# A change to a kernel

A Trainium2 kernel in raw Bass. Each change is traced through the code before it is run; then its result is given, and at the end why.

## The inputs

From the reference program:

~~~python
D_MODEL = 1024
BATCH = 1
SEQ = 512
DEPTH = 2
GRID_W = 64
CTX_LEN = 256
N_AB = (DEPTH + 1) // 2
N_C = DEPTH // 2
A_HEADS = 8
A_KV_HEADS = 2
A_HEAD_DIM = 64
A_WIDTH = A_HEADS * A_HEAD_DIM
A_KV_WIDTH = A_KV_HEADS * A_HEAD_DIM
WINDOW = 128
Q_BLOCK = WINDOW
ROPE_BASE = 10000.0
B_WIDTH = D_MODEL // 2
CONV_W = 3
AB_IN_WIDTH = 2 * A_WIDTH + 2 * A_KV_WIDTH + 4 * B_WIDTH
AB_OUT_WIDTH = A_WIDTH + B_WIDTH
C_HEADS = 8
C_KEY_DIM = 128
C_VAL_DIM = D_MODEL // C_HEADS
C_F_WIDTH = C_HEADS * C_KEY_DIM
C_I_WIDTH = C_HEADS * C_VAL_DIM
C_IN_WIDTH = 3 * C_F_WIDTH + 2 * C_I_WIDTH
CHUNK = 32
DEEPNORM_ALPHA = (2 * DEPTH) ** 0.25
DEEPNORM_BETA = (8 * DEPTH) ** -0.25
LN_EPS = 1e-5
RMS_EPS = 1e-6
N_EVEN = (DEPTH + 1) // 2
N_ODD = DEPTH // 2
HEAD_DIM = 64
ATT_HEADS = D_MODEL // (2 * HEAD_DIM)
ATT_WIDTH = ATT_HEADS * HEAD_DIM
ROPE_DIM = HEAD_DIM // 4
ROPE_THETA = 500000.0
DILATED_BRANCHES = ((128, 1), (512, 4), (2048, 16))
ATT_BLOCK = 128
NEG_INF = -1e30
def setup_inputs(seed=0):
    out = dict(first_inputs(seed))
    for name, value in second_inputs(seed + 1).items():
        if name != "x":
            out[name + "_2"] = value
    return out
def setup_inputs(seed=0):
    import zlib
    import numpy as np
    out = dict(_drawn_inputs(seed))
    spreads = {}
    factors = {'ctx': 3.771,
     'sink_ab': 64.0,
     'gnorm_c': 6.724,
     's5_a_re_2': 200.0,
     'rg_conv_b_2': 3.287,
     'rg_b_r_2': 62.602,
     'rg_b_i_2': 26.327,
     's5_a_im_2': 30.32,
     's5_log_dt_2': 36.08,
     's5_b_re_2': 42.248,
     's5_b_im_2': 40.176,
     's5_c_re_2': 41.632,
     's5_c_im_2': 40.872}
    for name, (base, spread) in spreads.items():
        noise = np.random.default_rng([zlib.crc32(name.encode()), seed]).standard_normal(out[name].shape)
        drawn = base * np.exp(spread * noise) if base else spread * noise
        out[name] = __import__('jax').numpy.asarray(drawn.astype(out[name].dtype))
    for name, factor in factors.items():
        out[name] = (out[name] * factor).astype(out[name].dtype)
    return out
~~~

## The kernel

This version passes the check below. Parts that the changes do not touch are left out, as marked.

~~~python
from contextlib import ExitStack
import numpy as np
import concourse.bass as bass
from concourse import mybir
F32 = mybir.dt.float32
U32 = mybir.dt.uint32
I32 = mybir.dt.int32
ALU = mybir.AluOpType
ACT = mybir.ActivationFunctionType
AX = mybir.AxisListType
P = 128
D = 1024
KD = D // P
L = 512
LC = 256
TL = L // P
TC = LC // P
LT = L + LC
HEADS = 8
DH = 64
AW = HEADS * DH
# ... lines 22 to 27 left out
WC = 256
WSLOTS = 3
HH = 2
# ... lines 31 to 33 left out
def table_layout():
# ... lines 35 to 37 left out
    at, out = 0, {}
# ... lines 39 to 100 left out
def program(nc, a, out, stop=99):
    lay, tw = table_layout()
    ctx = ExitStack()
    with ctx:
        sems = {}
        def sem(name):
            if name not in sems:
                sems[name] = ctx.enter_context(nc.semaphore(name))
            return sems[name]
# ... lines 110 to 116 left out
        def view(at, *dims, name="part"):
            made_views[0] += 1
            t = nc.alloc_sbuf_tensor_at(f"{name}{made_views[0]}", [P, *dims], F32, offset=base + 4 * at)
            return t[(slice(None),) * (1 + len(dims))]
# ... lines 121 to 124 left out
        IDENT, ONES = tab("ident"), tab("ones")
        VEC = view(take_words(256), 256, name="vectors")
        MOD = view(take_words(96), 2, 24, 2, name="mods")
# ... lines 128 to 131 left out
        GT = view(gt_at, 2, D, name="gate_rows")
# ... lines 133 to 135 left out
        HT = view(ht_at, KD, LT, name="acts")
# ... lines 137 to 143 left out
        filled = sem("psum_filled")
        emptied = {"v": sem("dve_emptied"), "a": sem("act_emptied")}
        units, order, by_engine = {}, [], {"v": 0, "a": 0}
# ... lines 147 to 150 left out
        released = []
        w = work
        AQ = view(w, 4, LT, name="a_q")
        AKV = view(w + 3072, 2, LT, name="a_kv")
        AY = view(w + 4608, KD, LT, name="a_y")
        AGA, AGB = AY[:, 0:4, :], AY[:, 4:8, :]
        AU = view(w + 10752, 4, LT + 4, name="a_u")
# ... lines 158 to 168 stand in the diff
        SC = view(w + 20752, KD, 32, name="silu_cond")
        PICK = tab("pick")
        assert w + 21008 <= 53100
        hg = [[view(w + 6144 * b + 1536 * k, HH, LT, name=("h_z", "h_t", "h_k", "h_p")[k]) for b in range(2)] for k in range(4)]
# ... lines 173 to 176 left out
        HSC = [view(at, TL * HH, P, name="h_scores") for at in (bc_at, w + 19456)]
# ... lines 178 to 184 left out
        assert w + 20480 <= 53100, free
        STEPS = [(hb, d) for hb in range(HEADS // HH) for d in range(2)]
        LAST = len(STEPS) - 1
        G_UNITS = [("g", c, part) for c in range(4) for part in range(2)]
        products = {}
        def c_slots(st):
            hb, d = STEPS[st]
            units = [("z", st + 1, part) for part in range(3)] if st + 1 < len(STEPS) else []
            if hb + 1 < HEADS // HH:
# ... lines 194 to 202 stand in the diff
        EU = view(w + 6144, 4, L, name="e_u")
        EPB = view(w + 8192, 2, L, name="e_probs")
        EPT = view(w + 9216, 2, L, name="e_probs_t")
        EOT = view(w + 10240, 2, AW, name="e_o")
# ... lines 207 to 301 left out
        def read_of(label):
            _, e, k = units[label]
            return emptied[e], k
        def product_filled(unit):
            return sem("products_filled"), products[unit] + 1
        def product_emptied(unit):
            return sem("products_emptied"), products[unit] + 1
        def product_bank(unit):
            return obank[products[unit] % 2]
        def fill_of(label):
            return filled, units[label][0] + 1
        def bank(label):
            return ring[units[label][0] % 3]
# ... lines 315 to 340 left out
        def cols(wap, c0, n=WC, k0=0, kt=KD):
            return [(0, n, wap[k0 * P:(k0 + kt) * P, c0:c0 + n].rearrange("(k p) n -> p k n", p=P))]
        AB_GATES = (("ga", 768), ("gb", 2816))
        AB_BETWEEN = (("bg", 1792), ("xb", 1280), ("cg", 2304))
# ... lines 345 to 369 stand in the diff
        for u, unit in enumerate(a_woven):
            place = min(A_PLACES - 1, A_PLACES * (2 * sum(a_costs[:u]) + a_costs[u]) // (2 * sum(a_costs)))
            AB_FILL.setdefault(2 * place, []).append(unit)
        mod_no = {}
        def att_blocks(kind, qt):
            if kind == "A":
                b = [(L, TL, None), (L + P, TL + 1, None)]
                if qt < TL:
                    if qt > 0:
                        b.append(((qt - 1) * P, qt - 1, tab("win_lo")))
                    b.append((qt * P, qt, None))
# ... lines 381 to 418 left out
        def _(pe):
            def take(label, engine):
                n = len(order)
                if n >= 3:
                    e, k = units[order[n - 3]][1:]
                    pe.wait_ge(emptied[e], k)
                by_engine[engine] += 1
                units[label] = (n, engine, by_engine[engine])
                order.append(label)
                return ring[n % 3]
            def chunk(pieces, kt=KD):
                n = len(chunks)
                s = n % WSLOTS
                chunks.append((pieces, kt))
                wcount[s] += 16 * len(pieces)
                pe.wait_ge(wload[s], wcount[s])
                return WR[:, s]
# ... lines 436 to 440 left out
            def gemm_f(name, wt, c0, n, ctx_on, eng, lat_on=True, pieces=None, lhs=None, rhs=HT):
                wv = chunk(pieces or cols(wt, c0, n))
# ... lines 443 to 543 left out
            def gemm_t(name, wt, c0, tiles, eng, act=HT, kts=(KD,)):
                groups = [g for g in (range(0, 4), range(4, 6)) if g.start < tiles]
                if len(kts) > 1:
                    ps = take(name + ".t0", eng)
                    k0 = 0
                    for ci, kt in enumerate(kts):
                        wv = chunk(cols(wt, c0, WC, k0, kt), kt)
# ... lines 551 to 562 left out
                wv = chunk(cols(wt, c0))
# ... lines 564 to 578 left out
            def mod_rows(l, j):
                mod_no[l, j] = len(chunks)
                wv = chunk(cols(a["w_ada"][l], j * WC))
                ps = take(f"mr{l}.{j}", "a")
                for k in range(KD):
                    q = 32 * (k % 4)
                    last = pe.matmul(ps[q:q + 32, 0:WC], SC[:, k, :], wv[:, k, :], start=k < 4, stop=k >= 4)
                last.then_inc(filled, 1)
                used_with_unit()
            def mod_turn(l, j):
                pe.wait_ge(*read_of(f"mr{l}.{j}"))
                ps = take(f"mod{l}.{j}", "a")
                for m in range(2):
                    last = pe.matmul(ps[:, 2 * m:2 * m + 2], MR[:, j % 2, m * P:(m + 1) * P], PICK, start=True, stop=True)
                last.then_inc(filled, 1)
            def mod_run(l, j0, j1):
                for j in range(j0, j1):
                    mod_rows(l, j)
# ... lines 597 to 610 stand in the diff
                    qt, place = divmod(i, HEADS)
                    h = HEAD[kind][place]
# ... lines 613 to 615 left out
                    elif what == "scores" and i % 2 == 0:
                        blocks = att_blocks(kind, qt)
                        both = [(take(f"{kind}s{i + x}", "a"), HEAD[kind][place + x]) for x in range(2)]
                        for b, (c0, _, mask) in enumerate(blocks):
# ... lines 620 to 650 left out
            pe.transpose(ps[:, 512:512 + 68], VR[0:68, 1, :], IDENT[0:68, 0:68]).then_inc(filled, 1)
# ... lines 652 to 654 left out
            mod_run(0, 0, 8)
            wab = a["w_in_ab"][0]
            def head_columns(at, c):
                return [(m * P + g * DH, DH, wab[:, at + (4 * g + 2 * c + m) * DH:at + (4 * g + 2 * c + m + 1) * DH]
                         .rearrange("(k p) n -> p k n", p=P)) for m in range(2) for g in range(2)]
            def head_rows(c):
                wt = a["w_out_ab"][0][:, c * WC:(c + 1) * WC]
                return [("rows", (64 * g, 64 * g + 64, 0, 4), wt[256 * g:256 * g + 256, :].rearrange("(k p) n -> p k n", p=DH)) for g in range(2)] + \
                    [("rows", (0, P, 4, KD), wt[AW:D, :].rearrange("(k p) n -> p k n", p=P))]
            for c in range(2):
# ... lines 665 to 673 stand in the diff
                ps = take(f"rope{c}", "v")
                for j, (src, i) in enumerate(tl):
                    last = pe.matmul(ps[:, j * L:(j + 1) * L], tab("rot_ax"), src[:, i, 0:L], start=True, stop=True)
# ... lines 677 to 689 stand in the diff
            def y_product(o, t, hi, lo):
                ts = slice(t * P, (t + 1) * P)
# ... lines 692 to 696 left out
            def y_unit(c, t):
                if t == 0:
                    parts_of["y", c] = split_chunk(f"y0.{c}", head_rows(c))
                ps = take(f"y0.{c}.{t}", "v")
                if c == 0:
                    pe.wait_ge(sem("y_lo"), t + 1)
                y_product(ps[:, 0:WC], t, *parts_of["y", c]).then_inc(filled, 1)
                if t == TL - 1:
# ... lines 705 to 717 stand in the diff
                    return
                nm, c, x, m = unit
                if x == 0 and m == 0:
                    parts_of[nm, c] = split_chunk(f"{nm}{c}", cols(wab, dict(AB_BETWEEN)[nm] + c * WC))
                hi, lo = parts_of[nm, c]
                t0, n = ((0, L), (L, LC))[x]
                ps = take(f"{nm}{c}.{x}{m}", "v")
# ... lines 725 to 744 left out
                last.then_inc(filled, 1)
                used_with_unit()
# ... lines 747 to 753 stand in the diff
            pe.wait_ge(*read_of("h1.3"))
            wc = a["w_in_c"][0]
# ... lines 756 to 789 stand in the diff
                ps = take(f"lv{st}.{i}", "v")
                W = HW[(7 * st + i) % 2]
# ... lines 792 to 806 left out
            def s5_rows():
# ... lines 808 to 810 left out
                pe.transpose(ps[:, 0:64], SROW[0:64, :], IDENT[0:64, 0:64]).then_inc(filled, 1)
            def turn_heads(hb, ps):
                pe.wait_ge(sem("c_y"), hb + 1)
                for j in range(HH):
                    for t in range(TL):
                        h = HH * hb + j
# ... lines 817 to 841 stand in the diff
                    for j, ch in enumerate(chs):
                        for h in range(HH):
                            o = (HH * j + h) * P
                            last = pe.transpose(ps[:, o:o + P], HZ[b][:, h, ch * P:(ch + 1) * P], IDENT)
# ... lines 846 to 851 left out
                for part, chs in enumerate((seq[0:4], seq[4:5])):
                    pe.wait_ge(*read_of(f"kt{st}.{part}"))
# ... lines 854 to 941 left out
            for c in range(2):
                wv = chunk(cols(we, 3 * AW + c * WC))
# ... lines 944 to 1097 left out
            for nm, wt in (("r", a["rg_w_r_2"][0]), ("i", a["rg_w_i_2"][0])):
                wv = chunk([(0, WC, wt.rearrange("h (k p) j -> p (h k) j", p=P))])
# ... lines 1100 to 1115 left out
        def _(sp):
# ... lines 1117 to 1122 left out
            for n, (pieces, kt) in enumerate(chunks):
                if n == 10:
                    sp.dma_start(TAB[:, TAB_FIRST:tw], a["tables"][:, TAB_FIRST:tw]).then_inc(sem("tables_in"), 16)
                if n >= WSLOTS:
                    sp.wait_ge(*released[n - WSLOTS])
# ... lines 1128 to 1135 left out
        def _(act):
# ... lines 1137 to 1143 left out
            def hi_upto(name):
                while made["a"] <= split_no[name]:
                    i = made["a"]
                    made["a"] += 1
                    slot, kt, w_hi, loaded, count_, by, done, _ = splits[i]
                    if by == "v":
                        continue
                    act.wait_ge(loaded, count_)
                    if i >= 2 and i != split_no["em1.0"]:
                        act.wait_ge(*released[split_chunks[i - 2]])
                    act.activation(w_hi[:, 0:kt, :], WR[:, slot, 0:kt, :], ACT.Copy).then_inc(done, 1)
# ... lines 1155 to 1164 left out
            for t in range(6):
                act.wait_ge(*fill_of(f"h0.{t}"))
                act.activation(HT[:, :, t * P:(t + 1) * P], bank(f"h0.{t}")[:, :].rearrange("p (k c) -> p k c", k=KD),
                               ACT.Copy).then_inc(emptied["a"], 1)
            def mod_row_copy(l, j):
                act.wait_ge(*fill_of(f"mr{l}.{j}"))
                if j >= 2:
                    act.wait_ge(*fill_of(f"mod{l}.{j - 2}"))
                act.activation(MR[:, j % 2, :], bank(f"mr{l}.{j}")[:, 0:WC], ACT.Copy).then_inc(emptied["a"], 1)
            def mod_columns(l, j):
                act.wait_ge(*fill_of(f"mod{l}.{j}"))
                for m in range(2):
                    g = 24 * l + 2 * j + m
                    ins = act.activation(MOD[:, l, 2 * j + m, :], bank(f"mod{l}.{j}")[:, 2 * m:2 * m + 2], ACT.Identity,
                                         bias=VEC[:, V_BADA + g:V_BADA + g + 1])
                ins.then_inc(emptied["a"], 1)
            def mod_run(l, j0, j1):
                for j in range(j0, j1):
                    mod_row_copy(l, j)
# ... lines 1184 to 1194 stand in the diff
            act.wait_ge(*fill_of("h0.5"))
            for i in range(2 * KD):
                t0, t1 = ((0, L), (L, LT))[i // KD]
                act.wait_ge(sem("h0_made"), i + 1)
                act.activation(H_HI[:, i % KD, t0:t1], HT[:, i % KD, t0:t1], ACT.Copy).then_inc(sem("h_hi"), 1)
            hi_upto("q1")
# ... lines 1201 to 1227 stand in the diff
                    qt, place = divmod(i, HEADS)
                    h = HEAD[kind][place]
# ... lines 1230 to 1232 left out
                    elif what == "scores":
# ... lines 1234 to 1249 left out
                    elif what == "turn" and i % 2 == 0:
# ... lines 1251 to 1255 left out
                        act.activation(PT[:, i % 2, 0:nb * P], ps[:, 0:nb * P], ACT.Copy).then_inc(emptied["a"], 1)
            def y_hi(qt):
                ts = slice(qt * P, (qt + 1) * P)
# ... lines 1259 to 1285 stand in the diff
            for unit in Y_AFTER:
                woven(unit)
# ... lines 1288 to 1290 left out
            def h1_tile(t):
                act.wait_ge(*fill_of(f"h1.{t}"))
                j = 0 if t < TL else 1
                for k in range(KD):
                    ins = act.activation(HT[:, k, t * P:(t + 1) * P], bank(f"h1.{t}")[:, k * P:(k + 1) * P], ACT.Identity,
                                         bias=MOD[:, 1, k, j:j + 1], scale=MOD[:, 1, 8 + k, j:j + 1])
                ins.then_inc(emptied["a"], 1)
            hi_upto("yc0.2")
            ln_root(1, 0, 4)
# ... lines 1300 to 1306 stand in the diff
            act.dma_start(GN, a["gnorm_c"][0].rearrange("(p o) -> p o", o=1)).then_inc(sem("gn_in"), 16)
            def take_product(unit):
                kind, k, part = unit
                act.wait_ge(*product_filled(unit))
                ps = product_bank(unit)
                two = ps[:, :].rearrange("p (t c) -> p t c", t=2)
                if kind == "z" and part < 2:
                    ins = act.activation(HZ[k % 2][:, part, 0:L], ps[:, 0:L], ACT.Copy)
                elif kind == "z":
                    ins = act.activation(HZ[k % 2][:, :, L:LT], two, ACT.Copy)
                elif kind == "q":
                    ins = act.activation(HQ[k % 2][:, part, :], ps[:, 0:L], ACT.Silu)
                elif kind == "i":
                    ins = act.activation(HI[k % 2][:, 2 * part:2 * part + 2, :], two, ACT.Copy)
                else:
                    if unit == G_UNITS[0]:
                        act.wait_ge(sem("hg_w"), 7 * (LAST - 1))
                    ins = act.activation(CG[k][:, 2 * part:2 * part + 2, :], two, ACT.Silu)
                ins.then_inc(sem("products_emptied"), 1)
            DEC = [SM[:, 128 + 12 * b:140 + 12 * b] for b in range(2)]
            def log1p_exp(st):
# ... lines 1328 to 1330 left out
                act.activation(t[:, :, :], t[:, :, :], ACT.Ln, bias=ONES[:, 0:1]).then_inc(sem("hg_ln"), 1)
# ... lines 1332 to 1360 left out
            def s5_row_loads():
                act.wait_ge(*read_of(f"lv{LAST - 1}.6"))
# ... lines 1363 to 1367 left out
            def heads_hi(hb):
                act.wait_ge(*fill_of(f"cy{hb}"))
# ... lines 1370 to 1397 stand in the diff
                    act.wait_ge(*fill_of(f"kt{st}.{part}"))
                    act.activation(HKT[part][:, :, :], bank(f"kt{st}.{part}")[:, 0:n * P].rearrange("p (h c) -> p h c", h=n),
                                   ACT.Copy).then_inc(emptied["a"], 1)
                level_exp(7 * st + 2)
                between(0)
                if st == LAST:
# ... lines 1404 to 1425 left out
            act.wait_ge(*fill_of(f"oi{LAST}"))
# ... lines 1427 to 1433 left out
            for k, nm in enumerate(("re", "im")):
                act.dma_start(SCRAW[k], a[f"s5_c_{nm}_2"][0].rearrange("(i g) c p -> (g c) i p", i=4)).then_inc(sem("s5_c_in"), 16)
                act.dma_start(SBRAW[k], a[f"s5_b_{nm}_2"][0].rearrange("(j g) p c -> (g p) j c", g=2)).then_inc(sem("s5_b_in"), 16)
# ... lines 1437 to 1478 left out
            def s5_weights(k):
                act.wait_ge(*fill_of(f"sw{k}1"))
                act.activation(SWT[k][:, 8:16, :], bank(f"sw{k}1")[:, :].rearrange("p (j c) -> p j c", j=8),
                               ACT.Copy).then_inc(emptied["a"], 1)
# ... lines 1483 to 1487 left out
            for c in range(2):
                act.wait_ge(*fill_of(f"eu{c}"))
                act.activation(U_TOK[:, 8 * c:8 * c + 8, :, :].rearrange("p j s c -> p s j c"),
                               bank(f"eu{c}")[:, :].rearrange("p (s j c) -> p s j c", s=CH, j=8), ACT.Copy).then_inc(emptied["a"], 1)
            for k in range(2):
                s5_weights(k)
            for k in range(2):
                act.activation(SBR4[k][:, :, :, :], SBB[k].unsqueeze(2).to_broadcast([P, PAIRS, CH, SC_]),
                               ACT.Copy).then_inc(sem("s5_rep"), 1)
# ... lines 1497 to 1504 left out
            def e_woven(unit):
                if unit[0] == "ev":
                    _, c, t = unit
                    act.wait_ge(*fill_of(f"ev{c}.{t}"))
                    act.activation(EV[:, t, c * WC:(c + 1) * WC], bank(f"ev{c}.{t}")[:, 0:WC], ACT.Copy).then_inc(emptied["a"], 1)
# ... lines 1510 to 1519 left out
            def y_hi_e(t):
# ... lines 1521 to 1524 left out
                act.activation(E_HI[:, :, ts], EY[:, :, ts], ACT.Copy).then_inc(sem("ey_hi"), 1)
# ... lines 1526 to 1542 left out
            def x_hi_parts(index):
                for t in range(TL):
                    ts = slice(t * P, (t + 1) * P)
                    act.wait_ge(*read_of(f"n{index + 2}.{t}"))
                    act.activation(X_HI[:, :, ts], NT[:, :, ts], ACT.Copy).then_inc(sem("x_hi"), 1)
            def ffn(l, n):
                x_hi_parts(2 * l)
                for step, (what, half, c) in enumerate(ffn_steps()):
                    if what == "pair":
# ... lines 1552 to 1558 left out
                        act.activation(F_HI[c - HALVES[half][0]][:, :, :], FSG[:, q % 2], ACT.Copy).then_inc(sem("f_hi"), 1)
                    else:
                        if half == 0:
                            for g in range(2):
                                act.wait_ge(*fill_of(f"fm{l}0{c}.{g}"))
                                act.activation(FX[:, 2 * g:2 * g + 2, c * 512:(c + 1) * 512],
                                               bank(f"fm{l}0{c}.{g}")[:, :].rearrange("p (t c) -> p t c", t=2), ACT.Copy).then_inc(emptied["a"], 1)
# ... lines 1566 to 1580 left out
            act.activation(SM[:, 216:224], SM[:, 216:224], ACT.Ln, bias=ONES[:, 0:1]).then_inc(sem("lam_ln"), 1)
            def gate(nm, h, dst, func, scale, bias):
                act.wait_ge(*fill_of(f"rg{nm}{h}"))
# ... lines 1584 to 1606 left out
            def out_hi(t):
                act.wait_ge(sem("rg_out"), t + 1)
                act.activation(R_HI[:, t, :], RM[:, t, :], ACT.Copy).then_inc(sem("rg_out_hi"), 1)
# ... lines 1610 to 1619 left out
            hi_upto("om1.0")
            for t in range(TL):
                out_squares(2, "om", 0, t, RJ)
            hi_upto("om1.1")
# ... lines 1624 to 1627 left out
        @block.vector
# ... lines 1629 to 1641 stand in the diff
                    ps = bank(f"{name}{t}")
                    j = 0 if t < TL else 1
                    for k in range(KD):
                        ins = dve.tensor_scalar(HT[:, k, t * P:(t + 1) * P], ps[:, k * P:(k + 1) * P], MOD[:, l, 8 + k, j:j + 1],
                                                MOD[:, l, k, j:j + 1], ALU.mult, ALU.add)
                    ins.then_inc(emptied["v"], 1)
            def join_part(label, c, t0, nt, tmp):
                dve.wait_ge(*fill_of(label))
                gate = GT[:, 0 if t0 < TL else 1, c * WC:(c + 1) * WC].unsqueeze(1).to_broadcast([P, nt, WC])
                xs = X[:, t0:t0 + nt, c * WC:(c + 1) * WC]
                ins = dve.tensor_tensor(tmp[:, 0:nt, :], bank(label)[:, 0:nt * WC].rearrange("p (t c) -> p t c", t=nt), gate, ALU.mult)
# ... lines 1653 to 1690 left out
            dve.wait_ge(*read_of("mod0.7"))
            for j, label, t0, t1 in ((0, "h0.3", 0, L), (1, "h0.5", L, LT)):
                dve.wait_ge(*read_of(label))
# ... lines 1694 to 1701 stand in the diff
            lat_u = lambda c: AU[:, 2 * c:2 * c + 2, 1:1 + L]
            ctx_u = lambda c: AU[:, 2 * c:2 * c + 2, L + 3:L + 3 + LC]
            def two(ps, n):
                return ps[:, 0:2 * n].rearrange("p (m t) -> p m t", m=2)
            cosb = lambda n: tab("cos_ax").unsqueeze(1).to_broadcast([P, n, L])
            sinb = lambda n: tab("sin_ax").unsqueeze(1).to_broadcast([P, n, L])
# ... lines 1708 to 1719 left out
            def conv_part(i, x):
                s0, n, d0 = ((0, L, 0), (L + 2, LC, L))[x]
                acc = ACV[:, i % 2, d0:d0 + n]
                wcol = lambda j: VEC[:, V_CONV + 4 * j + i:V_CONV + 4 * j + i + 1]
                link(dve.tensor_scalar(acc, AU[:, i, s0:s0 + n], wcol(0), None, ALU.mult))
                for j in (1, 2):
# ... lines 1726 to 1734 stand in the diff
                        dve.wait_ge(sem(f"x_again{c}"), 16)
                    join_part(f"y0.{c}.{t}", c, t, 1, ATMP)
                    return
                nm, c, x, m = unit
                i = 2 * c + m
                t0, n = ((0, L), (L, LC))[x]
                label = f"{nm}{c}.{x}{m}"
                if nm == "bg" and c == 0 and x == 0 and m == 0:
# ... lines 1743 to 1745 left out
                if nm == "bg":
                    ins = dve.tensor_tensor(AGB[:, i, t0:t0 + n], AGB[:, i, t0:t0 + n], ps, ALU.mult)
                else:
                    u = AU[:, i, 1:1 + L] if x == 0 else AU[:, i, L + 3:L + 3 + LC]
                    ins = dve.tensor_copy(u, ps) if nm == "xb" else dve.tensor_tensor(u, u, ps, ALU.mult)
# ... lines 1751 to 1757 stand in the diff
            def add_window(qt, scores):
                if qt >= TL:
# ... lines 1760 to 1764 left out
                elif qt == 0:
# ... lines 1766 to 1825 left out
            dve.wait_ge(sem("ctx_again"), 16)
# ... lines 1827 to 1834 stand in the diff
            QS = 128.0 ** -0.5
# ... lines 1836 to 1851 left out
                        dve.tensor_tensor_scan(HP[b][:, h, 0:L], tab("chunk"), HT_[b][:, h, 0:L], 0.0, ALU.mult, ALU.add)
                        last = dve.tensor_tensor_scan(HP[b][:, h, L:LT], tab("chunk", 0, LC), HT_[b][:, h, L:LT], 0.0, ALU.mult, ALU.add)
# ... lines 1854 to 1860 left out
                        dve.tensor_tensor_scan(HP[b][:, h, 1:L], HT_[b][:, h, 0:L - 1], tab("chunk", 1, L), 0.0, ALU.add, ALU.mult)
                        last = dve.tensor_tensor_scan(HP[b][:, h, L + 1:LT], HT_[b][:, h, L:LT - 1], tab("chunk", 1, LC), 0.0, ALU.add, ALU.mult)
# ... lines 1863 to 1968 left out
                dve.wait_ge(*read_of(f"cy{hb}"))
# ... lines 1970 to 1975 stand in the diff
                dve.wait_ge(*product_emptied(("q", hb, 1)))
# ... lines 1977 to 1998 left out
                else:
                    dve.wait_ge(sem("s5_dt_in"), 16)
                    dve.tensor_copy(SROW[32:48, :].rearrange("j (g p) -> j g p", g=2),
                                    SM[32:48, 240:242].unsqueeze(2).to_broadcast([16, 2, DH])).then_inc(sem("s5_dt_rows"), 1)
# ... lines 2003 to 2108 left out
            def scaled_diag(n, t, diag):
                dve.wait_ge(sem("x_roots"), 4 * (n - 1) + t + 1)
                link(dve.reciprocal(PRE_INV(t), PRE_INV(t)))
                dve.tensor_scalar(diag[:, t, :], IDENT, PRE_INV(t), None, ALU.mult).then_inc(sem("norm_diag"), 1)
            def normed(n, t, dst, v0):
                dve.wait_ge(*fill_of(f"n{n}.{t}"))
                dve.tensor_tensor(dst[:, :, t * P:(t + 1) * P], bank(f"n{n}.{t}")[:, :].rearrange("p (k c) -> p k c", k=KD),
                                  VEC[:, v0:v0 + 8].unsqueeze(2).to_broadcast([P, KD, P]), ALU.mult).then_inc(emptied["v"], 1)
# ... lines 2117 to 2316 left out
            def hi_upto(name):
                while made["v"] <= split_no[name]:
                    i = made["v"]
                    made["v"] += 1
                    slot, kt, w_hi, loaded, count_, by, done, _ = splits[i]
                    if by == "a":
                        continue
                    dve.wait_ge(loaded, count_)
                    dve.wait_ge(*released[split_chunks[i - 2]])
                    dve.tensor_copy(w_hi[:, 0:kt, :], WR[:, slot, 0:kt, :]).then_inc(done, 1)
# ... lines 2327 to 2329 left out
            def ffn(l, i, count):
# ... lines 2331 to 2335 left out
                at = 0
# ... lines 2337 to 2442 left out
        def _(pool):
# ... lines 2444 to 2463 left out
            for i in range(2 * KD):
                t0, t1 = ((0, L), (L, LT))[i // KD]
                pool.wait_ge(sem("h_hi"), i + 1)
                pool.tensor_tensor(H_LO[:, i % KD, t0:t1], HT[:, i % KD, t0:t1], H_HI[:, i % KD, t0:t1], ALU.subtract).then_inc(sem("h_lo"), 1)
            lo_upto("cg1")
            for qt in range(6):
# ... lines 2470 to 2474 left out
                pool.wait_ge(sem("y_hi"), qt + 1)
# ... lines 2476 to 2530 left out
            def x_lo_parts(index):
                for t in range(TL):
                    ts = slice(t * P, (t + 1) * P)
                    pool.wait_ge(sem("x_hi"), TL * index + t + 1)
                    pool.tensor_tensor(X_LO[:, :, ts], NT[:, :, ts], X_HI[:, :, ts], ALU.subtract).then_inc(sem("x_lo"), 1)
            def ffn(l):
# ... lines 2537 to 2543 left out
                at = 0
# ... lines 2545 to 2606 left out
~~~

## The check

Each version is built for the chip and then run in the instruction-level simulator with its race detector on. The run must end, and the outputs must be finite and agree with the reference within bounds. A version can fail by a data race, a semaphore race, a deadlock, NaN or inf, wrong values, a read of memory that it has not written, or a refusal by the build. The simulator fills memory that was never written with NaN and refuses most reads of bytes that still belong to an earlier tile.

## Change 1, to the kernel above

~~~diff
--- before.py
+++ after.py
@@ -158,11 +158,10 @@
         AVT = view(w + 13840, 6, P, name="a_v")
         APB = view(w + 14608, 2, 640, name="a_probs")
         APT = view(w + 15888, 2, 640, name="a_probs_t")
-        AOT = view(w + 17168, 2, AW, name="a_o")
         ACV = view(w + 18192, 2, LT, name="a_conv")
         ROT = view(w + 14608, 2, L, name="rot")
         TAB_FIRST = lay["pick"][1]
-        DG = view(w + 14608, KD, P, name="gate_diag_")
+        DG = view(w + 17168, KD, P, name="gate_diag_")
         VR = view(w, 2, P, name="vec_rows")
         MR = view(w + 19728, 2, WC, name="mod_rows_")
         ATMP = view(w + 20240, 2, WC, name="a_tmp")
@@ -194,9 +193,13 @@
                 units += [("iq"[d == 0], hb + 1, part) for part in range(2 if d == 0 else 3)]
             else:
                 units += G_UNITS[3:] if d else G_UNITS[:3]
-            places = range(8) if st == LAST else (0, 1, 2, 4, 7) if len(units) == 5 else (0, 1, 2, 3, 5, 7)
-            placed = dict(zip(places, units))
-            return [placed.get(i) for i in range(8)]
+            halves = [unit + (half,) for unit in units for half in range(2)]
+            if st == LAST:
+                share = (2, 2, 2, 2, 2, 0, 0, 0)
+            else:
+                share = (2, 2, 2, 1, 1, 1, 1, 0) if len(units) == 5 else (2, 2, 2, 1, 2, 1, 2, 0)
+            at = [sum(share[:i]) for i in range(9)]
+            return [halves[at[i]:at[i + 1]] for i in range(8)]
         EQK = view(w, 8, L, name="e_qk")
         EY = view(w + 16384, KD, L, name="e_y")
         EV = view(w + 4096, TL, AW, name="e_v")
@@ -345,25 +348,29 @@
         AB_UNITS = [(nm, c, x, m) for nm, _ in AB_BETWEEN for c in range(2) for x in range(2) for m in range(2)]
         Y_UNITS = [("y", c, t) for c in range(4) for t in range(TL)]
         Y_AFTER = Y_UNITS[-3:]
-        MOD_FIRST = 9
-        a_woven = []
+        MODS = [(0, j) for j in range(8, 12)] + [(1, j) for j in range(12)]
+        MODS_AHEAD, MODS_LATE = 5, 4
+        a_woven, mods_left = [], list(range(MODS_AHEAD, len(MODS) - MODS_LATE))
         for nm, c, x, m in AB_UNITS:
             a_woven.append((nm, c, x, m))
             if (nm, c, x) == ("cg", 1, 1):
-                a_woven += [("y_hi", 2 * m), ("y_hi", 2 * m + 1)]
-            if (nm, c, x, m) == ("cg", 1, 1, 1):
-                a_woven.insert(-2, ("x_again",))
-            if (x, m) == (1, 1):
-                a_woven.append(("mod", sum(u[0] == "mod" for u in a_woven)))
+                a_woven += [("x_again",)] * m + [("y_hi", 2 * m), ("y_hi", 2 * m + 1)]
+            elif (x, m) == (1, 1):
+                a_woven.append(("mod", mods_left.pop(0)))
+            if nm == "bg":
+                a_woven += {(0, 0, 0): [("gate_diag", 0)], (0, 0, 1): [("gate", 0)],
+                            (0, 1, 0): [("gate_diag", 1)], (0, 1, 1): [("gate", 1)]}.get((c, x, m), [])
         for unit in Y_UNITS[:-3]:
             a_woven.append(unit)
-            if unit[2] == TL - 1:
-                a_woven.append(("mod", sum(u[0] == "mod" for u in a_woven)))
-        a_woven.append(("last_mod",))
+            if unit[2] == TL - 1 and mods_left:
+                a_woven.append(("mod", mods_left.pop(0)))
+            if unit == ("y", 2, TL - 1):
+                a_woven += [("ctx_again",), ("last_mod",)]
+        assert not mods_left
         def fill_cost(unit):
-            if unit[0] in ("y_hi", "last_mod", "x_again"):
+            if unit[0] in ("y_hi", "last_mod", "x_again", "ctx_again", "gate_diag"):
                 return 0
-            return 2 * KD if unit[0] == "mod" else 3 * KD * (2 if unit[0] != "y" and unit[2] == 0 else 1)
+            return 2 * KD if unit[0] in ("mod", "gate") else 3 * KD * (2 if unit[0] != "y" and unit[2] == 0 else 1)
         A_PLACES = 24
         a_costs = [fill_cost(u) for u in a_woven]
         AB_FILL = {}
@@ -597,14 +604,17 @@
                     if j > j0:
                         mod_turn(l, j - 1)
                 mod_turn(l, j1 - 1)
-            def gate_rows(l, n):
-                for j in range(n):
-                    pe.wait_ge(sem(f"gate_diag{l}"), j + 1)
-                    ps = take(f"gate{l}.{j}", "a")
-                    for h in range(2):
-                        last = pe.matmul(ps[:, h * 512:(h + 1) * 512], ONES, DG[:, 4 * h:4 * h + 4, :],
-                                         start=True, stop=True)
-                    last.then_inc(filled, 1)
+            def mod_next(s):
+                if s:
+                    mod_turn(*MODS[s - 1])
+                mod_rows(*MODS[s])
+            def gate_row(l, j):
+                pe.wait_ge(sem(f"gate_diag{l}"), j + 1)
+                ps = take(f"gate{l}.{j}", "a")
+                for h in range(2):
+                    last = pe.matmul(ps[:, h * 512:(h + 1) * 512], ONES, DG[:, 4 * h:4 * h + 4, :],
+                                     start=True, stop=True)
+                last.then_inc(filled, 1)
             def attention(kind, q_of, k_of, v_of, PB, PT, fill=None):
                 n = NT_ATT[kind] * HEADS
                 for what, i in att_events(n, FILLS[kind]):
@@ -665,9 +675,9 @@
                 split_f(f"q{c}", head_columns(0, c),
                         "a", True, H_HI, H_LO, "a", None if c else sem("h_lo"))
             split_f("kv", cols(wab, 512), "a", True, H_HI, H_LO)
-            mod_run(0, 8, 12)
+            mod_next(0)
             split_f("ga0", head_columns(768, 0), "a", True, H_HI, H_LO)
-            gate_rows(0, 2)
+            mod_next(1)
             pe.wait_ge(sem("tables_in"), 32)
             pe.wait_ge(*read_of("kv.ctx"))
             for c, tl in enumerate(([(AQ, 0), (AQ, 1)], [(AQ, 2), (AQ, 3)], [(AKV, 0)])):
@@ -677,13 +687,16 @@
                 last.then_inc(filled, 1)
                 if c == 0:
                     split_f("ga1", head_columns(768, 1), "a", True, H_HI, H_LO)
+                    mod_next(2)
                 if c == 1:
                     split_f("gb0", cols(wab, 2816), "a", True, H_HI, H_LO)
+                    mod_next(3)
             ps = take("vtok", "a")
             for t in range(6):
                 last = pe.transpose(ps[:, t * P:(t + 1) * P], AKV[:, 1, t * P:(t + 1) * P], IDENT)
             last.then_inc(filled, 1)
             split_f("gb1", cols(wab, 2816 + WC), "a", True, H_HI, H_LO)
+            mod_next(4)
             pe.wait_ge(*read_of("vtok"))
             pe.wait_ge(sem("roped"), 3)
             parts_of = {}
@@ -705,13 +718,13 @@
                     used_with_unit()
             def between(unit):
                 if unit[0] == "mod":
-                    if unit[1]:
-                        mod_turn(1, unit[1] - 1)
-                    mod_rows(1, unit[1])
+                    mod_next(unit[1])
                     return
+                if unit[0] == "gate":
+                    gate_row(0, unit[1])
                 if unit[0] == "last_mod":
-                    mod_turn(1, MOD_FIRST - 1)
-                if unit[0] in ("y_hi", "last_mod", "x_again"):
+                    mod_turn(*MODS[-MODS_LATE - 1])
+                if unit[0] in ("gate", "gate_diag", "y_hi", "last_mod", "x_again", "ctx_again"):
                     return
                 if unit[0] == "y":
                     y_unit(*unit[1:])
@@ -747,7 +760,6 @@
             for t in range(TL):
                 pe.wait_ge(sem("x1_ready"), t + 1)
                 turn_tiles("h1.", X, (t,), "va"[t % 2])
-            mod_run(1, MOD_FIRST, 12)
             if stop <= 1:
                 return
             pe.wait_ge(*read_of("h1.2"))
@@ -756,34 +768,41 @@
             C_COLS = {"z": lambda key: 1024 * (1 + key % 2) + (key // 2) * WC, "q": lambda key: key * WC,
                       "i": lambda key: 3072 + key * WC, "g": lambda key: 4096 + key * WC}
             C_PARTS = {"z": 3, "q": 2, "i": 3, "g": 2}
-            c_weights = {}
+            c_weights, c_release = {}, {}
             def product(unit):
+                product_half(unit, 0)
+                product_half(unit, 1)
+            def product_half(unit, half):
                 kind, key, part = unit
-                if part == 0:
-                    c_weights[kind, key] = chunk(cols(wc, C_COLS[kind](key)))
+                if half == 0:
+                    if part == 0:
+                        c_weights[kind, key] = chunk(cols(wc, C_COLS[kind](key)))
+                        c_release[kind, key] = len(released)
+                        released.append((None, 0))
+                    n = products[unit] = len(products)
+                    if n >= 2:
+                        pe.wait_ge(sem("products_emptied"), n - 1)
+                n = products[unit]
                 wv = c_weights[kind, key]
-                n = products[unit] = len(products)
-                if n >= 2:
-                    pe.wait_ge(sem("products_emptied"), n - 1)
                 ps = obank[n % 2]
                 if kind in "zq" and part < 2:
-                    for k in range(KD):
+                    for k in range(KD // 2 * half, KD // 2 * (half + 1)):
                         last = pe.matmul(ps[:, 0:L], wv[:, k, part * P:(part + 1) * P], HT[:, k, 0:L],
                                          start=k == 0, stop=k == KD - 1)
                 elif kind == "z":
-                    for m in range(HH):
-                        for k in range(KD):
-                            last = pe.matmul(ps[:, m * LC:(m + 1) * LC], wv[:, k, m * P:(m + 1) * P], HT[:, k, L:LT],
-                                             start=k == 0, stop=k == KD - 1)
+                    for k in range(KD):
+                        last = pe.matmul(ps[:, half * LC:(half + 1) * LC], wv[:, k, half * P:(half + 1) * P], HT[:, k, L:LT],
+                                         start=k == 0, stop=k == KD - 1)
                 else:
-                    for j in range(2):
-                        t = 2 * part + j
-                        for k in range(KD):
-                            last = pe.matmul(ps[:, j * WC:(j + 1) * WC], HT[:, k, t * P:(t + 1) * P], wv[:, k, :],
-                                             start=k == 0, stop=k == KD - 1)
+                    t = 2 * part + half
+                    for k in range(KD):
+                        last = pe.matmul(ps[:, half * WC:(half + 1) * WC], HT[:, k, t * P:(t + 1) * P], wv[:, k, :],
+                                         start=k == 0, stop=k == KD - 1)
+                if half == 0:
+                    return
                 last.then_inc(sem("products_filled"), 1)
                 if part == C_PARTS[kind] - 1:
-                    released.append((sem("products_filled"), n + 1))
+                    released[c_release[kind, key]] = (sem("products_filled"), n + 1)
             def levels(st, i):
                 d = STEPS[st][1]
                 pe.wait_ge(sem("hg_w"), 7 * st + i + 1)
@@ -817,25 +836,32 @@
                         last = pe.transpose(ps[:, j * L + t * P:j * L + (t + 1) * P], HO[:, t, h * P:(h + 1) * P], IDENT)
                 last.then_inc(filled, 1)
             product(("z", 0, 0))
+            mod_rows(1, 8)
             product(("z", 0, 1))
+            mod_next(13)
             for t in (4, 5):
                 pe.wait_ge(sem("x1_ready"), t + 1)
                 turn_tiles("h1.", X, (t,), "va"[t % 2])
-            gate_rows(1, 1)
             pe.wait_ge(*read_of("h1.4"))
             pe.wait_ge(*read_of("h1.5"))
             product(("z", 0, 2))
-            for kind in "qi":
-                for part in range(C_PARTS[kind]):
-                    product((kind, 0, part))
+            mod_next(14)
+            product(("q", 0, 0))
+            mod_next(15)
+            product(("q", 0, 1))
+            mod_turn(1, 11)
+            product(("i", 0, 0))
+            gate_row(1, 0)
+            product(("i", 0, 1))
+            product(("i", 0, 2))
             for st, (hb, d) in enumerate(STEPS):
                 b, q = st % 2, hb % 2
                 Q_, I_ = HQ[q], HI[q]
                 seq = hg_seq(d)
                 slots = c_slots(st)
                 def between(i):
-                    if slots[i]:
-                        product(slots[i])
+                    for kind, key, part, half in slots[i]:
+                        product_half((kind, key, part), half)
                 pe.wait_ge(sem("hg_ks"), st + 1)
                 for part, chs in enumerate((seq[0:4], seq[4:5])):
                     ps = take(f"kt{st}.{part}", "a")
@@ -1184,11 +1210,13 @@
                     if j > j0:
                         mod_columns(l, j - 1)
                 mod_columns(l, j1 - 1)
-            def gate_tables():
-                for j in range(2):
-                    act.wait_ge(*fill_of(f"gate0.{j}"))
-                    ps = bank(f"gate0.{j}")
-                    act.activation(GT[:, j, :], ps[:, :], ACT.Copy).then_inc(emptied["a"], 1)
+            def gate_table(l, j):
+                act.wait_ge(*fill_of(f"gate{l}.{j}"))
+                act.activation(GT[:, j, :], bank(f"gate{l}.{j}")[:, :], ACT.Copy).then_inc(emptied["a"], 1)
+            def mod_next(s):
+                if s:
+                    mod_columns(*MODS[s - 1])
+                mod_row_copy(*MODS[s])
             act.wait_ge(sem("bada_ready"), 1)
             mod_run(0, 0, 8)
             hi_upto("q0")
@@ -1201,27 +1229,28 @@
             for c in range(2):
                 for x in (0, 1):
                     pair(f"q{c}" + (".lat", ".ctx")[x], AQ, c, x)
-                if c == 0:
-                    hi_upto("kv")
+                hi_upto(("kv", "ga0")[c])
             for x in (0, 1):
                 pair("kv" + (".lat", ".ctx")[x], AKV, 0, x)
-            mod_run(0, 8, 12)
-            hi_upto("ga0")
+            mod_next(0)
             hi_upto("ga1")
             for x in (0, 1):
                 pair("ga0" + (".lat", ".ctx")[x], AGA, 0, x, ACT.Silu)
-            gate_tables()
+            mod_next(1)
             hi_upto("gb0")
             for x in (0, 1):
                 pair("ga1" + (".lat", ".ctx")[x], AGA, 1, x, ACT.Silu)
+            mod_next(2)
             hi_upto("gb1")
             for x in (0, 1):
                 pair("gb0" + (".lat", ".ctx")[x], AGB, 0, x, ACT.Silu)
+            mod_next(3)
             act.wait_ge(*fill_of("vtok"))
             act.activation(AVT[:, :, :], ring[units["vtok"][0] % 3][:, 0:6 * P].rearrange("p (t c) -> p t c", t=6), ACT.Copy).then_inc(emptied["a"], 1)
             hi_upto("bg0")
             for x in (0, 1):
                 pair("gb1" + (".lat", ".ctx")[x], AGB, 1, x, ACT.Silu)
+            mod_next(4)
             def attention(kind, PB, PT, scale, sink, between, fill=None):
                 n = NT_ATT[kind] * HEADS
                 for what, i in att_events(n, FILLS[kind]):
@@ -1259,27 +1288,32 @@
                 act.wait_ge(sem("conv"), 6 if qt < TL else 8)
                 act.wait_ge(sem("A_normed"), qt + 1)
                 act.activation(Y_HI[:, :, ts], AY[:, :, ts], ACT.Copy).then_inc(sem("y_hi"), 1)
-            names = [f"{nm}{c}" for nm, _ in AB_BETWEEN for c in range(2)]
+            AB_NAMES = [nm for nm, _ in AB_BETWEEN]
+            names = [f"{nm}{c}" for nm in AB_NAMES for c in range(2)]
             def woven(unit):
                 if unit[0] == "mod":
-                    if unit[1]:
-                        mod_columns(1, unit[1] - 1)
-                    mod_row_copy(1, unit[1])
+                    mod_next(unit[1])
                 elif unit[0] == "last_mod":
-                    mod_columns(1, MOD_FIRST - 1)
+                    mod_columns(*MODS[-MODS_LATE - 1])
+                elif unit[0] == "gate":
+                    gate_table(0, unit[1])
                 elif unit[0] == "x_again":
                     act.wait_ge(*fill_of("cg1.11"))
                     for c in range(4):
                         cs = slice(c * WC, (c + 1) * WC)
                         act.dma_start(X[:, 0:TL, cs], a["x"][0][:, cs].rearrange("(t p) n -> p t n", p=P)).then_inc(sem(f"x_again{c}"), 16)
+                elif unit[0] == "ctx_again":
                     act.dma_start(X[:, TL:6, :], a["ctx"][0].rearrange("(t p) n -> p t n", p=P)).then_inc(sem("ctx_again"), 16)
                 elif unit[0] == "y_hi":
                     y_hi(unit[1])
                 elif unit[0] == "y":
-                    if unit[2] == 0:
+                    if unit[2] == 2:
                         hi_upto(f"y0.{unit[1] + 1}" if unit[1] < 3 else "yc0.0")
-                elif unit[2:] == (0, 0):
-                    hi_upto((names + ["y0.0"])[names.index(f"{unit[0]}{unit[1]}") + 1])
+                elif unit[0] == "cg" and unit[1] == 1:
+                    if unit[2:] == (1, 0):
+                        hi_upto("y0.0")
+                elif unit[0] in AB_NAMES and unit[2:] == (0, 0):
+                    hi_upto(names[names.index(f"{unit[0]}{unit[1]}") + 1])
             attention("A", APB, APT, 0.125, True, lambda i: None, woven)
             for qt in range(4, 6):
                 y_hi(qt)
@@ -1300,7 +1334,6 @@
             hi_upto("yc0.3")
             h1_tile(1)
             h1_tile(3)
-            mod_run(1, MOD_FIRST, 12)
             ln_root(2, 4, 6)
             if stop <= 1:
                 return
@@ -1370,28 +1403,32 @@
                 act.activation(C_HI[:, HH * hb:HH * hb + HH, :], bank(f"cy{hb}")[:, :].rearrange("p (j t) -> p j t", j=HH),
                                ACT.Copy, scale=GN).then_inc(sem("cy_hi"), 1)
             take_product(("z", 0, 0))
+            mod_row_copy(1, 8)
             take_product(("z", 0, 1))
+            mod_next(13)
             h1_tile(5)
-            act.wait_ge(*fill_of("gate1.0"))
-            ps = bank("gate1.0")
-            act.activation(GT[:, 0, :], ps[:, :], ACT.Copy).then_inc(emptied["a"], 1)
             take_product(("z", 0, 2))
             keys(0)
+            mod_next(14)
             log1p_exp(0)
-            for part in range(2):
-                take_product(("q", 0, part))
+            take_product(("q", 0, 0))
+            mod_next(15)
+            take_product(("q", 0, 1))
+            mod_columns(1, 11)
             take_product(("i", 0, 0))
             state_factors(0)
             level_exp(0)
             level_exp(1)
+            gate_table(1, 0)
             take_product(("i", 0, 1))
             take_product(("i", 0, 2))
             for st, (hb, d) in enumerate(STEPS):
                 more = st + 1 < len(STEPS)
                 slots = c_slots(st)
                 def between(i):
-                    if slots[i]:
-                        take_product(slots[i])
+                    for kind, key, part, half in slots[i]:
+                        if half:
+                            take_product((kind, key, part))
                 if st:
                     act.wait_ge(*fill_of(f"su{st - 1}.1"))
                 for part, n in enumerate((4 * HH, HH)):
@@ -1629,13 +1666,10 @@
         def _(dve):
             ch_ = Chain(dve, "dve_chain")
             link = ch_.link
-            def gate_diag(l, n):
-                for j in range(n):
-                    if j:
-                        dve.wait_ge(*fill_of(f"gate{l}.{j - 1}"))
-                    dve.tensor_tensor(DG[:, :, :], IDENT.unsqueeze(1).to_broadcast([P, KD, P]),
-                                      MOD[:, l, 16:24, j].unsqueeze(2).to_broadcast([P, KD, P]),
-                                      ALU.mult).then_inc(sem(f"gate_diag{l}"), 1)
+            def gate_diag(l, j):
+                dve.tensor_tensor(DG[:, :, :], IDENT.unsqueeze(1).to_broadcast([P, KD, P]),
+                                  MOD[:, l, 16:24, j].unsqueeze(2).to_broadcast([P, KD, P]),
+                                  ALU.mult).then_inc(sem(f"gate_diag{l}"), 1)
             def modulated(l, name, tiles):
                 for t in tiles:
                     dve.wait_ge(*fill_of(f"{name}{t}"))
@@ -1694,8 +1728,6 @@
                 for k in range(KD):
                     dve.tensor_scalar(HT[:, k, t0:t1], HT[:, k, t0:t1], MOD[:, 0, 8 + k, j:j + 1], MOD[:, 0, k, j:j + 1],
                                       ALU.mult, ALU.add).then_inc(sem("h0_made"), 1)
-            dve.wait_ge(*read_of("mod0.11"))
-            gate_diag(0, 2)
             for i in range(4):
                 for e in (0, L + 1, L + 2, LT + 3):
                     dve.memset(AU[:, i, e:e + 1], 0.0)
@@ -1726,9 +1758,18 @@
                     link(dve.scalar_tensor_tensor(out=acc, in0=AU[:, i, s0 + j:s0 + j + n], scalar=wcol(j), in1=acc,
                                                   op0=ALU.mult, op1=ALU.add))
                 dve.tensor_tensor(AGB[:, i, d0:d0 + n], acc, AGB[:, i, d0:d0 + n], ALU.mult).then_inc(sem("conv"), 1)
+            AB_NAMES, conv_left = [nm for nm, _ in AB_BETWEEN], []
             def ab_unit(unit):
-                if unit[0] in ("mod", "y_hi", "last_mod", "x_again"):
+                if unit[0] == "gate_diag":
+                    if unit[1]:
+                        dve.wait_ge(*fill_of("gate0.0"))
+                    else:
+                        dve.wait_ge(*read_of("mod0.11"))
+                    gate_diag(0, unit[1])
+                if unit[0] not in AB_NAMES + ["y"]:
                     return
+                while conv_left:
+                    conv_part(*conv_left.pop(0))
                 if unit[0] == "y":
                     _, c, t = unit
                     if t == 0:
@@ -1751,7 +1792,7 @@
                 ins.then_inc(emptied["v"], 1)
                 dve.wait_ge(*read_of(label))
                 if nm == "cg":
-                    conv_part(i, x)
+                    conv_left.append((i, x))
             def dil_row(qt):
                 off = P * (qt * (qt + 1) // 2)
                 return tab("dil", off, off + (qt + 1) * P)
@@ -1827,8 +1868,6 @@
             layer_norm(1, "x1", 0, 4, 32, lambda t: join_part(f"yc0.{t}", t, 4, 2, ATMP))
             modulated(1, "h1.", (0, 2))
             layer_norm(2, "x1", 4, 6, 32)
-            dve.wait_ge(*read_of("mod1.11"))
-            gate_diag(1, 1)
             if stop <= 1:
                 return
             modulated(1, "h1.", (4,))
@@ -1970,6 +2009,8 @@
             MS = SM[:, 160:192].rearrange("p (t h) -> p t h", t=TL)
             abs_z(0)
             log_f_and_sums(0)
+            dve.wait_ge(*read_of("mod1.11"))
+            gate_diag(1, 0)
             state_operands(0)
             for st, (hb, d) in enumerate(STEPS):
                 more = st + 1 < len(STEPS)
~~~

### Trace

1. Hunks in order.
   - Views: AOT goes, and DG moves from w+14608 to w+17168.
   - `c_slots`: unit halves are dealt by `share`.
   - `a_woven`: MODS list, gate units, and `ctx_again` as its own unit.
   - PE: `mod_next` and `gate_row` are added. Mods and gates are spread through the projections, the attention and the C prologue. `product_half` and a `released` placeholder come in.
   - ACT: matching order, with `hi_upto` calls moved.
   - DVE: single `gate_diag`, deferred `conv_part`, and the layer 1 diagonal after `log_f_and_sums(0)`.

2. Space in layer 0. APT is w+15888 plus 2*640 = w+17168. DG takes 8*128 = 1024 words, so it ends at w+18192, exactly where ACV starts. Those are the words AOT had. No printed line after the change names AOT. The DVE attention body is left out, so a use there cannot be ruled out from the page.

3. MODS indices. Entries 0..3 are (0,8)..(0,11) and 4..15 are (1,0)..(1,11). Five are run ahead, s=0..4. `mods_left` is 5..11, seven entries.
   - The `(1, 1)` tails of bg0, bg1, xb0, xb1 and cg0 pop 5..9. cg1 enters the first branch and pops none.
   - y columns 0 and 1 pop 10 and 11, so the assert holds.
   - `MODS[-MODS_LATE - 1]` is MODS[11] = (1,7), the entry left unturned.
   - The C prologue runs `mod_rows(1, 8)` (s=12), then 13, 14, 15, then `mod_turn(1, 11)`. Every j is made once, on PE and on ACT alike.

4. Could MR be overwritten too soon when the layer changes? `mod_row_copy(1, 0)` has j<2 and so no explicit wait, and MR[0] last held (0,10). ACT's `mod_next(3)`... that call turns MODS[2] = (0,10), so `mod_columns(0, 10)` has already waited for that fill. For (1,1), `mod_next(5)` first runs `mod_columns` of (1,0), and `mod_next(4)` ran (0,11). Both slots are free.

5. Ring order before attention on PE: mr0.8, ga0, mod0.8, mr0.9, rope0, ga1, mod0.9, mr0.10, rope1, gb0, mod0.10, mr0.11, rope2, vtok, gb1, mod0.11, mr1.0. ACT takes its share in the same order.
   Weight chunks: kv=a, mod8=a+1, ga0=a+2, mod9=a+3, ga1=a+4. ACT's `hi_upto("ga1")` needs chunk a+4, whose load waits for released[a+1], the fill of mr0.8, which is issued before ga0. gb0=a+6 needs mr0.9, gb1=a+8 needs mr0.10, and bg0=a+10 needs mr0.11. ACT has served each before the `hi_upto` that depends on it.

6. Gate units in the attention. Total cost is 864 + 13*24 + 7*16 + 2*16 = 1320.
   - `gate_diag 0` has midpoint 48, place 0. `gate 0` has 104, place 1. `gate_diag 1` has 136, place 2. `gate 1` has 184, place 3.
   - DVE waits `read_of("mod0.11")`, filled in `mod_next(4)`, before reading MOD columns 16..23.
   - The second diagonal waits `fill_of("gate0.0")`, so PE has finished reading DG. PE waits `gate_diag0` at j+1. No cycle forms.
   - GT is then written by ACT. The first y join follows a PE wait on `y_lo`, whose chain runs through ACT's later `y_hi`, so the read is ordered.

7. Do `y_hi` waits survive the deferred convolution? At unit cg(1,1,0) the DVE first flushes the one queued part, (3,0), which is the sixth increment. `y_hi(0)` and `y_hi(1)` follow that unit and need 6. The eighth part is flushed at the head of y(0,0), and only qt 4 and 5 need 8. Six parts are i=0,1 for both x and i=2,3 for x=0, so every latent column is covered. The queue never holds two, and AU of that i is not rewritten in between.
   `y_hi(3)` sits at 976/1320*24 = 17.7, event 34, after qt 3 ended at event 31. Its place was 17 before too.

8. y weights. With cg0=k: mod9 k+1, cg1 k+2, y0.0 k+3, mod10 k+4, y0.1 k+5, mod11 k+6, y0.2 k+7, y0.3 k+8. At y(c,2) the next split waits for split i-2, which is complete; y0.3's load needs k+5 (y0.1), finished at y(1,3). `yc0.0` at k+9 needs mod11. The loads can advance. `ctx_again` is only issued later, and `dve.wait_ge(sem("ctx_again"), 16)` stays ahead of its use.

9. `product_half`. Shares sum to 10 (five units), 12 (six) and 10 (LAST), equal to the number of halves.
   - In a six-unit step slot 4 gets u3 half 1 then u4 half 0, and ACT takes on half 1 only. Product n waits for n-1 emptied, i.e. product n-2, which ACT took at an earlier slot.
   - z and q now pause after k=3 with the group open. The Trainium skill's PSUM page says a first matmul clears bits over its whole bank in the written quadrants. The work shown in between uses `ring`, while the other product sits in the other obank, and a product's half 1 precedes the next half 0.
   - In i and g, half 1's `start` clears the bits of finished half 0, but not its data, and nothing adds to half 0 again.

10. The `released` placeholder. z0=c gets an entry at once, then mod8 c+1 and mod9 c+2 append theirs, so positions match chunks. Chunk mod10 (c+3) waits for released[c], z part 2, which PE issues before `mod_next(14)`. q0=c+4, mod11=c+5 and i0=c+6 wait for c+1, c+2 and c+3. The SP block is traced later, so no `(None, 0)` is read.

11. C prologue order. PE: mr1.8, mod1.8, mr1.9, h1.4, h1.5, mod1.9, mr1.10, mod1.10, mr1.11, mod1.11, gate1.0. ACT agrees. DVE reaches `gate_diag(1, 0)` after `log_f_and_sums(0)`. It waits for mod1.11, which ACT reads after `log1p_exp(0)` and q part 1, neither of which needs DG. ACT's `state_factors(0)` comes later. PE's `gate_row` then proceeds; its ring slot needs mod1.10 emptied. No cycle is visible.

12. Memory in that prologue. MR is w+19728..20240, inside HSC[1] at w+19456..20480. Score fills from PE come in the step loop, after `mod_turn(1, 11)`, and the skill's TensorE page has matmuls complete in program order, so a copy gated on such a fill follows the last MR read. SC starts at w+20752, above the C bound w+20480. DG at w+17168..18192 is past `hg`, which ends at w+12288. The views of lines 173 to 184 are left out, so whether `level_exp(0)` or an early i or q take lands there is not shown.

13. Weighing. Indices, ring order, weight releases and conv counts close. The riskiest new access is the layer 1 DG write, under C views that are not printed. Its MOD read is closed by `dve.wait_ge(*read_of("mod1.11"))` and its PE read by the `gate_diag1` wait. If something fails, a race on DG is the likeliest, ahead of a leftover AOT name. The forecast is that the version passes.

Verdict before the run: it passes the check (chance of passing: 69 in 100).

### Result

The version passed the check. It also gave the right result on a Trainium2 chip.

## Why change 1 passed

A near version failed with a data race:

~~~text
RaceCondition: Single-core race (core 0)
WRITE(weights_raw9_57) without proper synchronization with prior op READ(weights_raw9_57) which is PE instruction #2666, but this WRITE is only synchronized with PE instructions through #2665. The current op is SDMA packets on HWDGE queue of SP (qSPDynamicHW) engines 0,1,2,3,4,5,6,7,8,9,10,11,12,13,14,15 (#88 on engine 0).
Prior Instruction I-3311 :  PE Matmult out=[dt.float32@obank1_set:[[512, 128], [1, 512]]] in=[dt.float32@acts8_56_set:[[6144, 128], [1, 512]], dt.float32@weights_raw9_57_set+4224:[[6144, 128], [1, 128]]] start_tensor_calc=True stop_tensor_calc=False tile_size=(128, 128) tile_position=(0, 0) 
[cut]
~~~

From that version to this one:

~~~diff
--- before.py
+++ after.py
@@ -769,5 +769,5 @@
                       "i": lambda key: 3072 + key * WC, "g": lambda key: 4096 + key * WC}
             C_PARTS = {"z": 3, "q": 2, "i": 3, "g": 2}
-            c_weights = {}
+            c_weights, c_release = {}, {}
             def product(unit):
                 product_half(unit, 0)
@@ -778,4 +778,6 @@
                     if part == 0:
                         c_weights[kind, key] = chunk(cols(wc, C_COLS[kind](key)))
+                        c_release[kind, key] = len(released)
+                        released.append((None, 0))
                     n = products[unit] = len(products)
                     if n >= 2:
@@ -801,5 +803,5 @@
                 last.then_inc(sem("products_filled"), 1)
                 if part == C_PARTS[kind] - 1:
-                    released.append((sem("products_filled"), n + 1))
+                    released[c_release[kind, key]] = (sem("products_filled"), n + 1)
             def levels(st, i):
                 d = STEPS[st][1]
~~~

The place most easily broken is the weight-slot release list. SP pairs entries with chunks by position: `sp.wait_ge(*released[n - WSLOTS])`. The change puts `mod_rows(1, 8)` between z0's parts 0 and 1, while z0's last read of its chunk is part 2. With z0 as chunk c, an entry appended only at the last part comes after those of mr1.8 and mr1.9, so released[c] becomes mr1.8's fill. Chunk c+3 goes into z0's slot and could load before parts 1 and 2 have read it.

The near version did exactly that, and its message fits. The slot stride is 2048 elements, so weights +4224 is slot 2 (4096) plus 128, with k = 0 and part 1. The output is obank1, product 1, with `start_tensor_calc=True`. The message has the write ordered only through #2665 and the read at #2666. The unit issued just before z part 1 is mr1.8, so #2665 is very likely its last matmul.

Here `released.append((None, 0))` reserves the position when the chunk is taken, and `released[c_release[kind, key]] = (sem("products_filled"), n + 1)` fills it after the last part. Chunk c+3 then waits for z part 2. The rule, that list position must equal chunk number, comes from the code.

The trace in hindsight. Step 10 decided it: it gives z0 position c through the placeholder and makes chunk c+3 wait for z part 2, the very order whose absence raced in the near version. One detail of step 9 is false: z does not pause. The z parts are always the first three units of a step, every share begins 2, 2, 2, and `product` runs both halves back to back, so only q is left with its group open between slots. The slip does not touch the verdict. The recounts agree: cost 1320, gate places 0 to 3, shares 12, 10 and 10, and released[c] to released[c+3].

Step 13 ranked DG as the riskiest access; the near version's run points to step 10's list instead. Steps 2 and 12 rested on left-out lines (the attention body, the C views, the score fills), and so did part of step 6 (the y_lo chain). The pass settles their doubts about an AOT name and a DG overlap for the check, and the chip run gave the right result too.

To carry over. When other chunk users are interleaved between the parts of a unit that holds one weight chunk, check that any release list indexed by chunk number gets its entry in the order in which chunks are taken, and that the entry names the last read.
